# Two modulated transformer layers with attention, convolution, gated recurrence and feed-forward networks

A Trainium2 kernel in raw Bass, and a series of changes to it. Each change is traced through the code, then its result is given.

SP streams weight chunks into the two slots of `raw`, Scalar copies each chunk into `w_hi`, and Vector's `split_lo` subtracts the two to form `w_lo`. The tensor engine's `product` then runs three matmuls per k-tile and column range on the high and low parts into the PSUM views `G[0]` and `G[1]`. Chunk number 2 * `half` + `j` is counted in `s_raw`, `s_hi`, `s_lo` and `s_gemm`, and SP refills a slot of `raw` once `s_lo` shows that the earlier chunk of that slot has been split. GpSimd builds the attention bias `bx` head by head, ordered against Vector's maxima by `s_bx` and `s_mx`. Each engine runs its own program, and every order between engines comes from semaphores.

## The inputs

The reference program's inputs, by name, type and shape:

~~~text
x: float32 [1, 512, 1024]
c: float32 [1, 1024]
ctx: float32 [1, 256, 1024]
c_ctx: float32 [1024]
ada_w: float32 [2, 1024, 6144]
ada_b: float32 [2, 6144]
norm_mix_g: float32 [2, 1024]
norm_ffn_g: float32 [2, 1024]
ffn_w_gate: float32 [2, 1024, 2816]
ffn_w_up: float32 [2, 1024, 2816]
ffn_w_down: float32 [2, 2816, 1024]
ab_w_in: float32 [1, 1024, 2560]
na_q_norm_g: float32 [1, 64]
na_k_norm_g: float32 [1, 64]
na_rpb: float32 [1, 8, 15, 31]
conv_w: float32 [1, 31, 512]
conv_b: float32 [1, 512]
conv_ln_g: float32 [1, 512]
conv_ln_b: float32 [1, 512]
ab_w_out: float32 [1, 1024, 1024]
ml_w_in: float32 [1, 1024, 3104]
ml_conv_w: float32 [1, 5, 1024]
ml_conv_b: float32 [1, 1024]
ml_gate_b: float32 [1, 32]
ml_norm_g: float32 [1, 1024]
ml_w_out: float32 [1, 1024, 1024]
~~~

## The kernel

This version passes the check below. Parts that the changes do not touch are left out, as marked.

~~~python
import concourse.bass as bass
from concourse import mybir
from contextlib import ExitStack
import numpy as np
D = 1024
KT = D // 128
LAT, CTX = 512, 256
T = LAT + CTX
F = 2816
FT = F // 128
GD_END = 59
GROUPS = ((0, 8), (8, 8), (16, 6))
GRID = 64
ROWS = LAT // GRID
WIN = 16
TAPS = 31
MTAPS = 5
EPS = 1e-6
BIG = 1e30
CH = LAT // 128
NC = T // 128
R_V = 0
R_AB = R_V + 4
R_O0 = R_AB + 16
R_F0 = R_O0 + 8
R_ML = R_F0 + 2 * FT + 24
R_GATE = R_ML + 16
R_O1 = R_GATE + 8
R_F1 = R_O1 + 8
NR = R_F1 + 2 * FT + 24
SM = {}
# ... lines 32 to 37 left out
NSM = _at
CN = {}
# ... lines 40 to 44 left out
NCN = _at
KB_OFF = (0, 64, 192, 320, 448)
VSLOT = {1: 0, 2: 1, 3: 2, 5: 3, 6: 4, 0: 5, 4: 6}
VPIECES = ((1, 64, 128), (2, 192, 128), (3, 320, 128), (5, 512, 128), (6, 640, 128), (0, 0, 64), (4, 448, 64))
# ... lines 49 to 55 left out
def program(nc, A, out):
    f32, f32r = mybir.dt.float32, mybir.dt.float32r
    ACT, ALU, AX = mybir.ActivationFunctionType, mybir.AluOpType, mybir.AxisListType
    ctx = ExitStack()
    with ctx:
        def sb(name, shape, dt=f32):
            return ctx.enter_context(nc.sbuf_tensor(name, shape, dt))
        def sem(name):
            return ctx.enter_context(nc.semaphore(name))
        X = sb("X", [128, KT, T])
        h_hi, h_lo = sb("h_hi", [128, KT, T], f32r), sb("h_lo", [128, KT, T], f32r)
        c_hi, c_lo = sb("c_hi", [128, KT, T], f32r), sb("c_lo", [128, KT, T], f32r)
        raw = sb("raw", [128, 2, 1024])
        w_hi, w_lo = sb("w_hi", [128, 2, KT, 128], f32r), sb("w_lo", [128, 2, KT, 128], f32r)
        adaw = sb("adaw", [128, 2, 1024])
        small = sb("small", [128, NSM])
        const = sb("const", [128, NCN])
        mod = sb("mod", [128, 96, 2])
        amod = sb("amod", [128, 4, KT, 2])
        sT = sb("sT", [128, KT, 32])
        NSCR = 11000
        scr = sb("scr", [128, NSCR])
        PS = ctx.enter_context(nc.psum_tensor("PS", [128, 8, 512], f32))
        PSf = PS[:, :, :].rearrange("p b n -> p (b n)")
        G = [PSf[:, 0:1024], PSf[:, 1024:2048]]
        x_spill = nc.dram_tensor("x_spill", (128, KT, LAT), f32, kind="Internal").ap()
        def cn(name):
            return const[:, CN[name][0]:CN[name][1]]
        def sm(name, i, n=1):
            return small[:, SM[name][0] + i:SM[name][0] + i + n]
# ... lines 86 to 107 left out
        braw, at = carve(Xf, at, ROWS, 8, 32)
        assert at <= KT * T
        Vt, at = carve(scr, 0, 7, 512)
        bx, at = carve(scr, at, 448 + 512 + 448)
# ... lines 112 to 121 left out
        BX = (0, 448, 960)
# ... lines 123 to 125 left out
        kw, at = carve(Xf, at, 2, NC, 128)
        assert at <= KT * T
        vaug, at = carve(scr, 0, 2, NC, 129)
        qpad, at = carve(scr, at, LAT + 4)
# ... lines 130 to 167 left out
        wg_raw = Eb[:, 0:256]
        wg_hi, wg_lo = (v[:, 0, 0:256].rearrange("p (k n) -> p k n", k=KT) for v in (c_hi, c_lo))
        s_raw = [sem("raw0_loaded"), sem("raw1_loaded")]
        s_hi, s_lo, s_gemm = sem("w_hi_ready"), sem("w_lo_ready"), sem("product_done")
        s_gf = [sem("psum0_free"), sem("psum1_free")]
        s_small, s_x, s_const = sem("small_loaded"), sem("x_loaded"), sem("const_loaded")
# ... lines 174 to 192 left out
        s_rel = sem('relu_done')
        s_PTa, s_rr = sem("probsT_full_ready"), sem("rsum_inverse")
        s_spill, s_back = sem("x_spilled"), sem("x_back")
        s_gw, s_wgh, s_wgl, s_g1, s_g2 = sem("gatew_loaded"), sem("gatew_hi"), sem("gatew_lo"), sem("gate_pe"), sem("gate_dve")
        s_g3 = sem("gate_act")
        s_pad, s_mcv, s_sil, s_rot, s_rope = sem("padded"), sem("mconv_step"), sem("silu_ready"), sem("rot_done"), sem("rope_step")
        s_kT, s_kw, s_vt1, s_vtp, s_va = sem("k_transposed"), sem("kw_ready"), sem("vt_ready"), sem("vt_transposed"), sem("vaug_ready")
        s_su, s_st = sem("update_done"), sem("state_step")
        s_kq, s_rs2, s_R, s_E2, s_ib, s_qi = (sem("kq_done"), sem("rsel_ready"), sem("R_done"), sem("E_ready"),
                                              sem("inter_ready"), sem("qi_ready"))
        s_km, s_Pm, s_num, s_den, s_hs, s_ha = (sem("kqm_ready"), sem("pm_ready"), sem("num_done"), sem("den_step"),
                                                sem("head_out"), sem("head_sum"))
        s_rn, s_rna, s_hn = sem("rms_act"), sem("rms_dve"), sem("head_normed")
        s_hT, s_og, s_otmp, s_ohi, s_ocat = (sem("headT_done"), sem("o_sigmoid"), sem("o_tmp"), sem("o_hi"), sem("ocat_ready"))
        s_out = sem("out_stored")
        block = ctx.enter_context(nc.Block())
        NORM_T = (T, T, T, LAT)
        def norm_cols(w):
            return ((0, 0, LAT), (1, LAT, T)) if NORM_T[w] == T else ((0, 0, LAT),)
        @block.sync
        def _(sp):
            sp.dma_start(small[:], A["small"]).then_inc(s_small, 16)
            scr_w = scr[:, 0:8192].rearrange("p (a n) -> p a n", a=8)
            for i in range(2):
                sp.dma_start(scr_w[:, 4 * i:4 * i + 4], A["ada"][4 * i:4 * i + 4].rearrange("a p n -> p a n"))\
                  .then_inc(s_ada0[i], 16)
            sp.dma_start(X[:], A["xT"]).then_inc(s_x, 16)
            sp.dma_start(const[:], A["const"]).then_inc(s_const, 16)
            for i in range(2, 4):
                sp.wait_ge(s_adm, 4 * (i - 1))
                sp.dma_start(scr_w[:, 4 * i - 8:4 * i - 4], A["ada"][4 * i:4 * i + 4].rearrange("a p n -> p a n"))\
                  .then_inc(s_ada0[i], 16)
            for r in range(2):
                sp.dma_start(raw[:, r], A["w"][r]).then_inc(s_raw[r], 16)
            with sp.Fori(1, NR // 2) as i:
                r = sp.snap(2 * i)
                for j in range(2):
                    src = A["w"][bass.ds(sp.snap(r + j), 1)].rearrange("a p n -> p (a n)")
                    sp.wait_ge(s_lo, r + (j - 1))
                    sp.dma_start(raw[:, j], src).then_inc(s_raw[j], 16)
        @block.gpsimd
        def _(pool):
            pool.wait_ge(s_h, 8)
            for v in (glu[:], bx[:]):
                nc.gpsimd.memset(v, 0.0).then_inc(s_zero, 1)
            for c in range(16):
                src = bass.AP(A["rpb"].tensor, 7 * 384 + 7 * 48 + 15 - c, [[384, 8], [-48, 64], [1, 32]])
                pool.dma_start(braw[8 * c:8 * c + 8].rearrange("p a h k -> p (a h) k"), src).then_inc(s_braw, 16)
            pool.wait_ge(s_braw, 256)
            pool.wait_ge(s_zero, 2)
            for H in range(8):
                if H:
                    pool.wait_ge(s_mx, 4 * H)
                for kind, first, k0, k1, kb0, kn, keep in (
                        (0, 256, 8, 16, 8, 8, "low"), (0, 320, 16, 24, 16, 16, None), (0, 320, 24, 32, 16, 16, "high"),
                        (1, 256, 0, 16, 0, 16, "low"), (1, 384, 16, 32, 16, 16, "high"),
                        (2, 256, 0, 8, 0, 16, "low"), (2, 256, 8, 16, 0, 16, None), (2, 384, 16, 24, 16, 8, "high")):
                    dst = bx[:, BX[kind] + first:BX[kind] + first + 8 * kn].rearrange("p (a k) -> p a k", a=8)
                    dst = dst[:, :, k0 - kb0:k1 - kb0]
                    src = braw[:, :, H, k0:k1]
                    if keep is None:
                        i = nc.gpsimd.tensor_copy(dst, src)
                    elif keep == "low":
                        i = nc.gpsimd.affine_select(out=dst, in_=src, compare_op=ALU.is_ge, fill=-BIG, base=8 * k0 + 7,
                                                    pattern=[[0, 8], [8, k1 - k0]], channel_multiplier=-1)
                    else:
                        i = nc.gpsimd.affine_select(out=dst, in_=src, compare_op=ALU.is_ge, fill=-BIG, base=120 - 8 * k0,
                                                    pattern=[[0, 8], [-8, k1 - k0]], channel_multiplier=1)
                    i.then_inc(s_bx, 1)
            pool.wait_ge(s_g2, GD_END)
            for n in range(16):
                H, d = n // 2, n % 2
                if n:
                    pool.wait_ge(s_R, n)
                row = nrow[0:48, d, None, :].to_broadcast([48, CH, 128])
                pick = ident[0:48, H:32:8][:, :, None].to_broadcast([48, CH, 128])
                nc.gpsimd.tensor_tensor(rsel[0:48].rearrange("p (c i) -> p c i", c=CH), row, pick, ALU.mult)\
                    .then_inc(s_rs2, 1)
        def split_hi(act, half, j, first=False):
            act.wait_ge(s_raw[j], 16 * half + 16)
            if not first:
                act.wait_ge(s_gemm, 2 * half + (j - 1))
            nc.scalar.activation(w_hi[:, j], raw[:, j].rearrange("p (k n) -> p k n", k=KT), ACT.Copy).then_inc(s_hi, 1)
        def split_lo(dve, half, j):
            dve.wait_ge(s_hi, 2 * half + (j + 1))
            nc.vector.tensor_tensor(w_lo[:, j], raw[:, j].rearrange("p (k n) -> p k n", k=KT),
                                    w_hi[:, j].bitcast(f32), ALU.subtract).then_inc(s_lo, 1)
        def product(pe, half, j, m_hi, m_lo, cols, k_tiles=KT, first=False, part=None):
            k0, k1 = part or (0, k_tiles)
            if k0 == 0:
                pe.wait_ge(s_lo, 2 * half + (j + 1))
                if not first:
                    pe.wait_ge(s_gf[j], half)
            n = 3 * k0
            for k in range(k0, k1):
                for w, m in ((w_hi, m_hi), (w_hi, m_lo), (w_lo, m_hi)):
                    n += 1
                    for a, b in cols:
                        last = nc.tensor.matmul(G[j][:, a:b], w[:, j, k], m[:, k, a:b],
                                                start=(n == 1), stop=(n == 3 * k_tiles))
            if k1 == k_tiles:
                last.then_inc(s_gemm, 1)
        BOTH = ((0, LAT), (LAT, T))
        ONLY = ((0, LAT),)
        SSA = PSf[:, 2048:2048 + T]
        SSB = PSf[:, 3072:3072 + T]
        ADP, ADM = PSf[:, 5 * 512:5 * 512 + 32], PSf[:, 0:16]
        PB, OB = (6, 2), (7, 3)
        ADQ = PSf[:, 5 * 512:5 * 512 + 8]
        ADA_UNIT = (0, 1, 2, 3, 5, 6, 7, 8)
        LAY_COLS = (BOTH, ONLY)
        SH1, SC1, G1, SH2, SC2, G2 = (8 * i for i in range(6))
        NORM_SH = (SH1, SH2, 48 + SH1, 48 + SH2)
        NORM_SC = (SC1, SC2, 48 + SC1, 48 + SC2)
        MOD_N = (1, 5, 17, 17)
        XUP = {1: R_O0 + 8, 2: R_ML, 3: R_O1 + 8}
        def attn_hi(act, hp, u):
            h, t, U = u // 6, u % 6, 12 * hp + u
            act.wait_ge(s_O, U + 1)
            dst, src = attn_views(c_hi, hp, h, t, U)
            nc.scalar.activation(dst, src, ACT.Copy).then_inc(s_ahi, 1)
# ... lines 314 to 329 left out
        def _(act):
            def ada_load(a):
                if a >= 18:
                    act.wait_ge(s_adm, a - 1)
                act.dma_start(adaw[:, a % 2], A["ada"][a]).then_inc(s_adl[a % 2], 16)
            def norm(w):
                cols = NORM_T[w]
                if w == 0:
                    act.wait_ge(s_x, 16)
                else:
                    for j in range(2):
                        act.wait_ge(s_gf[j], XUP[w] // 2)
                for k in range(KT):
                    n = 8 * w + k
                    if k >= 2:
                        act.wait_ge(s_nss, n - 1)
                    nc.scalar.activation(nt[:, k % 2, 0:cols], X[:, k, 0:cols], ACT.Square).then_inc(s_nsq, 1)
                act.wait_ge(s_nss, 8 * w + 8)
                nc.scalar.activation(nrs[:, 0:cols], SSA[:, 0:cols], ACT.Ln, scale=1.0 / D, bias=eps[:]).then_inc(s_nln, 1)
                act.wait_ge(s_nln, w + 1)
                nc.scalar.activation(nrs[:, 0:cols], nrs[:, 0:cols], ACT.Exp, scale=-0.5).then_inc(s_nrs, 1)
                act.wait_ge(s_amod, (1, 2, 4, 4)[w])
                na = 16 * w
                for k in range(KT):
                    n = 8 * w + k
                    act.wait_ge(s_nt, n + 1)
                    if k >= 2:
                        act.wait_ge(s_h, n - 1)
                    for s, a, b in norm_cols(w):
                        nc.scalar.activation(nt2[:, k % 2, a:b], nt[:, k % 2, a:b], ACT.Identity,
                                             scale=amod[:, w, k, s:s + 1],
                                             bias=mod[:, NORM_SH[w] + k, s:s + 1]).then_inc(s_naf, 1)
                        na += 1
                    act.wait_ge(s_naf, na)
                    nc.scalar.activation(h_hi[:, k, 0:cols], nt2[:, k % 2, 0:cols], ACT.Copy).then_inc(s_nhi, 1)
            def ffn(layer):
                cols = NORM_T[2 * layer]  if layer == 0 else LAT
                R = R_F0 if layer == 0 else R_F1
                for g, (f0, nf) in enumerate(GROUPS):
                    with act.Fori(0, nf) as i:
                        half = act.snap(i + R // 2)
                        n = act.snap(i + layer * FT + f0)
                        split_hi(act, half, 1)
                        act.wait_ge(s_gemm, 2 * half + 1)
                        act.wait_ge(s_gf[1], half)
                        nc.scalar.activation(sg[:, 0:cols], G[0][:, 0:cols], ACT.Silu).then_inc(s_gf[0], 1)
                        split_hi(act, half + 1, 0)
                        act.wait_ge(s_gf[1], half + 1)
                        nc.scalar.activation(c_hi[:, bass.ds(i, 1), 0:cols].rearrange("p a n -> p (a n)"),
                                             ftmp[:, 0:cols], ACT.Copy).then_inc(s_hhi, 1)
                    R += 2 * nf
                    last = 1 if (layer == 1 and g == 2) else 0
                    with act.Fori(0, 4 - last) as i:
                        half = act.snap(i + R // 2)
                        na = act.snap(4 * i + (48 + 16 * g))
                        if layer == 0:
                            for q in range(4):
                                src = A["ada"][bass.ds(act.snap(na + q), 1)].rearrange("a p n -> p (a n)")
                                if q == 0:
                                    act.wait_ge(s_adm, na)
                                act.dma_start(adaf[:, q], src).then_inc(s_adf[q], 16)
                        split_hi(act, half, 1)
                        split_hi(act, half + 1, 0)
                        if layer == 0:
                            act.wait_ge(s_adm, na + 4)
                            nc.scalar.activation(adr_f, PS[:, 4], ACT.Copy).then_inc(s_adr, 1)
                    if last:
                        split_hi(act, (NR - 2) // 2, 1)
                    R += 8
            def out_proj(layer):
                R = R_O0 if layer == 0 else R_O1
                with act.Fori(0, 4) as i:
                    half = act.snap(i + R // 2)
                    split_hi(act, half, 1)
                    split_hi(act, half + 1, 0)
# ... lines 405 to 430 left out
            for hp in range(4):
                r = R_AB + 4 * hp
                half = r // 2
                split_hi(act, half, 1)
# ... lines 435 to 538 left out
            def rms_rstd(hp):
                sq8 = ssq[:].rearrange("p h c -> p (h c)")
                act.wait_ge(s_rna, 4 * hp + 4)
                nc.scalar.activation(sq8, sq8, ACT.Ln, scale=1.0 / 128, bias=eps[:]).then_inc(s_rn, 1)
                act.wait_ge(s_rn, 2 * hp + 1)
                nc.scalar.activation(sq8, sq8, ACT.Exp, scale=-0.5).then_inc(s_rn, 1)
# ... lines 545 to 548 left out
            for hp in range(4):
# ... lines 550 to 564 left out
                for u in range(4):
                    n, h, d, H = 4 * hp + u, u // 2, u % 2, 2 * hp + u // 2
                    E = Eb[:]
# ... lines 568 to 606 left out
        def _(dve):
            V = nc.vector
            def norm(w):
                cols = NORM_T[w]
                if w == 0:
                    dve.wait_ge(s_x, 16)
                dve.wait_ge(s_nrs, w + 1)
                def scaled(k):
                    V.tensor_tensor(nt[:, k % 2, 0:cols], X[:, k, 0:cols], nrs[:, 0:cols], ALU.mult).then_inc(s_nt, 1)
                scaled(0)
                for k in range(KT):
                    n = 8 * w + k
                    if k + 1 < KT:
                        if k >= 1:
                            dve.wait_ge(s_nhi, n)
                        scaled(k + 1)
                    dve.wait_ge(s_nhi, n + 1)
                    V.tensor_tensor(h_lo[:, k, 0:cols], nt2[:, k % 2, 0:cols], h_hi[:, k, 0:cols].bitcast(f32),
                                    ALU.subtract).then_inc(s_h, 1)
            def mod_add(a, n, src):
                b = small[:, SM["ada_b"][0]:SM["ada_b"][1]]
                V.tensor_tensor(mod[:, a:a + n], src, b[:, a:a + n, None].to_broadcast([128, n, 2]), ALU.add)\
                    .then_inc(s_mod, 1)
            def gain(w, g):
                V.scalar_tensor_tensor(out=amod[:, w], in0=mod[:, NORM_SC[w]:NORM_SC[w] + 8], scalar=1.0,
                                       in1=g[:, :, None].to_broadcast([128, 8, 2]), op0=ALU.add, op1=ALU.mult)\
                    .then_inc(s_amod, 1)
# ... lines 634 to 641 left out
            def ffn(layer):
                cols = T if layer == 0 else LAT
                segs = norm_cols(2 * layer + 1) if layer == 0 else ((0, 0, LAT),)
                R = R_F0 if layer == 0 else R_F1
                for g, (f0, nf) in enumerate(GROUPS):
                    with dve.Fori(0, nf) as i:
                        half = dve.snap(i + R // 2)
                        n = dve.snap(i + layer * FT + f0)
                        split_lo(dve, half, 1)
                        split_lo(dve, half + 1, 0)
                        dve.wait_ge(s_gf[0], half + 1)
                        dve.wait_ge(s_gemm, 2 * half + 2)
                        V.tensor_tensor(ftmp[:, 0:cols], G[1][:, 0:cols], sg[:, 0:cols], ALU.mult).then_inc(s_gf[1], 1)
                        dve.wait_ge(s_hhi, n + 1)
                        V.tensor_tensor(c_lo[:, bass.ds(i, 1), 0:cols].rearrange("p a n -> p (a n)"), ftmp[:, 0:cols],
                                        c_hi[:, bass.ds(i, 1), 0:cols].bitcast(f32).rearrange("p a n -> p (a n)"),
                                        ALU.subtract).then_inc(s_hid, 1)
                    R += 2 * nf
                    last = 1 if (layer == 1 and g == 2) else 0
                    with dve.Fori(0, 4 - last) as i:
                        half = dve.snap(i + R // 2)
                        o = dve.snap(2 * i)
                        split_lo(dve, half, 1)
                        residual(half, 0, o, 48 * layer + G2, segs)
                        split_lo(dve, half + 1, 0)
                        residual(half, 1, o + 1, 48 * layer + G2, segs)
                        if layer == 0:
                            a = dve.snap(4 * i + (48 + 16 * g))
                            rnd = dve.snap(i + (12 + 4 * g))
                            dve.wait_ge(s_ads, rnd + 1)
                            b = small[:, SM["ada_b"][0]:SM["ada_b"][1]]
                            V.tensor_tensor(mod[:, bass.ds(a, 4)], ADQ.rearrange("p (a s) -> p a s", s=2),
                                            b[:, bass.ds(a, 4)][:, :, None].to_broadcast([128, 4, 2]), ALU.add)\
                                .then_inc(s_mod, 1)
                    if last:
                        half = (NR - 2) // 2
                        split_lo(dve, half, 1)
                        residual(half, 0, 6, 48 * layer + G2, segs)
                        residual(half, 1, 7, 48 * layer + G2, segs)
                    R += 8
            def out_proj(layer, segs):
                R = R_O0 if layer == 0 else R_O1
                with dve.Fori(0, 4) as i:
                    half = dve.snap(i + R // 2)
                    o = dve.snap(2 * i)
                    split_lo(dve, half, 1)
                    residual(half, 0, o, 48 * layer + G1, segs)
                    split_lo(dve, half + 1, 0)
                    residual(half, 1, o + 1, 48 * layer + G1, segs)
            V.memset(sT[:], 0.0).then_inc(s_sz, 1)
            V.memset(eps[:], EPS).then_inc(s_eps, 1)
            dve.wait_ge(s_small, 16)
            V.tensor_scalar(qg8[:], sm("q_g", 0), 0.125, None, ALU.mult).then_inc(s_q8, 1)
            dve.wait_ge(s_ads, 4)
            mod_add(0, 16, ADP.rearrange("p (a s) -> p a s", s=2))
            dve.wait_ge(s_mod, 1)
            gain(0, sm("mix_g", 0, 8))
            norm(0)
            split_lo(dve, 0, 0)
            for i in range(4):
                split_lo(dve, (i + 1) // 2, (i + 1) % 2)
                dve.wait_ge(s_vX, i + 1)
                V.tensor_copy(Vt[:, 0:5, 128 * i:128 * i + 128],
                              PSf[:, 2048:2048 + 640].rearrange("p (b f) -> p b f", b=5)).then_inc(s_v, 1)
                V.tensor_copy(Vt[0:64, 5:7, 128 * i:128 * i + 128],
                              PSf[0:64, 2048 + 640:2048 + 896].rearrange("p (b f) -> p b f", b=2)).then_inc(s_v, 1)
            dve.wait_ge(s_q8, 1)
            dve.wait_ge(s_zero, 2)
            cs = [0]
            def conv_steps(hp, n):
                for _ in range(n):
                    j = cs[0] - TAPS * hp
                    if j >= TAPS:
                        return
                    y, src, w = convy[:, hp], glu[:, j:j + 798], sm("conv_w", TAPS * hp + j)
                    if j:
                        dve.wait_ge(s_conv, cs[0])
                        V.scalar_tensor_tensor(out=y, in0=src, scalar=w, in1=y, op0=ALU.mult, op1=ALU.add)\
                            .then_inc(s_conv, 1)
                    else:
                        dve.wait_ge(s_gf[0], R_AB // 2 + 2 * hp + 2)
                        V.tensor_scalar(y, src, w, sm("conv_b", hp), ALU.mult, ALU.add).then_inc(s_conv, 1)
                    cs[0] += 1
            def attn_lo(hp, u):
                h, t, U = u // 6, u % 6, 12 * hp + u
                dve.wait_ge(s_ahi, U + 1)
                dst, src = attn_views(c_lo, hp, h, t, U)
                hi, _ = attn_views(c_hi, hp, h, t, U)
                V.tensor_tensor(dst, src, hi.bitcast(f32), ALU.subtract).then_inc(s_alo, 1)
            for hp in range(4):
                r = R_AB + 4 * hp
                half = r // 2
                split_lo(dve, half, 1)
                split_lo(dve, half + 1, 0)
                for x in range(2):
                    dve.wait_ge(s_rs, 2 * hp + x + 1)
                    g, rs, gn = G[x], rsb[:, x], (qg8[:], sm("k_g", 0))[x]
                    gr = g[:, 0:LAT].rearrange("p (a c) -> p a c", a=ROWS)
                    rr = rs[:, 0:LAT].rearrange("p (a c) -> p a c", a=ROWS)
                    def scale(dst, a, b):
                        return V.scalar_tensor_tensor(out=dst, in0=a, scalar=gn, in1=b, op0=ALU.mult, op1=ALU.mult)
                    if x == 0:
                        scale(qB[:, 0:LAT].rearrange("p (c a) -> p a c", a=ROWS), gr, rr)
                        scale(qB[:, LAT:T], g[:, LAT:T], rs[:, LAT:T]).then_inc(s_gf[x], 1)
                    else:
                        for b, n in enumerate((8, 16, 16, 16, 8)):
                            c0 = (0, 8, 24, 40, 56)[b]
                            scale(kB[:, KB_OFF[b]:KB_OFF[b] + 8 * n].rearrange("p (a c) -> p a c", a=ROWS),
                                  gr[:, :, c0:c0 + n], rr[:, :, c0:c0 + n])
                        scale(kB[:, LAT:T], g[:, LAT:T], rs[:, LAT:T]).then_inc(s_gf[x], 1)
                split_lo(dve, half + 1, 1)
                dve.wait_ge(s_gf[1], half + 2)
                if hp:
                    dve.wait_ge(s_conv, TAPS * hp)
                V.tensor_tensor(glu[:, 15:15 + LAT], G[0][:, 0:LAT], sgm[:, 0:LAT], ALU.mult)
                V.tensor_tensor(glu[:, 557:557 + CTX], G[0][:, LAT:T], sgm[:, LAT:T], ALU.mult).then_inc(s_gf[0], 1)
                split_lo(dve, half + 2, 0)
                def biased_max(u):
                    h, t, U = u // 6, u % 6, 12 * hp + u
                    H = 2 * hp + h
                    nk = 256 + sum(b[2] for b in key_blocks(t)[2:])
                    m, ng = atmp[:, U % 2:U % 2 + 1], atmp[:, 2 + U % 2:3 + U % 2]
                    dve.wait_ge(s_S, U + 1)
                    if t < 4:
                        dve.wait_ge(s_bx, 8 * (H + 1))
                        if U >= 2:
                            dve.wait_ge(s_Tr, U - 1)
                        kind = (0, 1, 1, 2)[t]
                        V.tensor_tensor_reduce(out=Pb[:, U % 2, 0:nk], in0=PS[:, 4 + U % 2, 0:nk],
                                               in1=bx[:, BX[kind]:BX[kind] + nk], scale=1.0, scalar=-3e38,
                                               op0=ALU.add, op1=ALU.max, accum_out=m).then_inc(s_mx, 1)
                        dve.wait_ge(s_mx, 4 * H + t + 1)
                        V.tensor_scalar(ng, m, -1.0, None, ALU.mult).then_inc(s_neg, 1)
                    else:
                        V.tensor_reduce(out=ng, in_=PS[:, 4 + U % 2, 0:nk], axis=AX.X, op=ALU.max, negate=True)\
                            .then_inc(s_neg, 1)
                biased_max(0)
                for u in range(12):
                    t, U = u % 6, 12 * hp + u
                    if u < 11:
                        biased_max(u + 1)
                    nk = 256 + sum(b[2] for b in key_blocks(t)[2:])
                    rinv = atmp[:, 6 + U % 2:7 + U % 2]
                    dve.wait_ge(s_E, U + 1)
                    V.reciprocal(rinv, atmp[:, 4 + U % 2:5 + U % 2]).then_inc(s_rr, 1)
                    dve.wait_ge(s_rr, U + 1)
                    V.tensor_scalar(Pb[:, U % 2, 0:nk], Pb[:, U % 2, 0:nk], rinv, None, ALU.mult).then_inc(s_Pn, 1)
                    conv_steps(hp, 3 if u < 7 else 2)
                    if u >= 2:
                        attn_lo(hp, u - 2)
                attn_lo(hp, 10)
                attn_lo(hp, 11)
                dve.wait_ge(s_ads, 6 + 2 * hp)
                mod_add(16 + 8 * hp, 8, ADM.rearrange("p (a s) -> p a s", s=2))
            assert cs[0] == 4 * TAPS
            dve.wait_ge(s_mod, 5)
            gain(1, sm("ffn_g", 0, 8))
            dve.wait_ge(s_lns, 1)
            for i in range(4):
                for y, m in ((convy[:, i, 0:LAT], SSA[:, 0:LAT]), (convy[:, i, 542:798], SSA[:, LAT:T])):
                    V.scalar_tensor_tensor(out=y, in0=m, scalar=-1.0 / 512, in1=y, op0=ALU.mult, op1=ALU.add)\
                        .then_inc(s_lnd, 1)
            dve.wait_ge(s_lnd, 8)
            dve.wait_ge(s_lna, 2)
            for i in range(4):
                if i >= 2:
                    dve.wait_ge(s_lna, 2 * i)
                for (a, b), y in (((0, LAT), convy[:, i, 0:LAT]), ((LAT, T), convy[:, i, 542:798])):
                    V.tensor_tensor(lnt[:, i % 2, a:b], y, lnm[:, 0, a:b], ALU.mult).then_inc(s_lnd, 1)
                dve.wait_ge(s_lna, 2 * i + 4)
                V.tensor_tensor(c_lo[:, 4 + i], lnm[:, 1], c_hi[:, 4 + i].bitcast(f32), ALU.subtract).then_inc(s_cat, 1)
            dve.wait_ge(s_x, 32)
            out_proj(0, norm_cols(0))
            norm(1)
            ffn(0)
            dve.wait_ge(s_mod, 17)
            gain(2, sm("mix_g", 8, 8))
            gain(3, sm("ffn_g", 8, 8))
            norm(2)
            dve.wait_ge(s_wgh, 1)
            V.tensor_tensor(wg_lo.rearrange("p k n -> p (k n)"), wg_raw,
                            wg_hi.rearrange("p k n -> p (k n)").bitcast(f32), ALU.subtract).then_inc(s_wgl, 1)
            g2 = [0]
            def step(i):
                g2[0] += 1
                i.then_inc(s_g2, 1)
                dve.wait_ge(s_g2, g2[0])
            def dch(v):
                return v.rearrange("p (d c h) -> p d c h", d=2, c=NC)
            dve.wait_ge(s_g1, 1)
            step(V.tensor_tensor(gall[:], PS[:, 4, 0:192].rearrange("p (c n) -> p c n", c=NC),
                                 gb[:, None, :].to_broadcast([128, NC, 32]), ALU.add))
            fg = gall[:, :, 16:32]
            b0 = bb[:, 0].rearrange("p (c n) -> p c n", c=NC)
            step(V.scalar_tensor_tensor(out=b0, in0=fg, scalar=-1.0, in1=fg, op0=ALU.mult, op1=ALU.min))
            dve.wait_ge(s_g3, 2)
            for d in range(2):
                i = V.scalar_tensor_tensor(out=lf[:, d], in0=fg[:, :, 8 * d:8 * d + 8], scalar=0.0,
                                           in1=b0[:, :, 8 * d:8 * d + 8], op0=ALU.min, op1=ALU.subtract)
            step(i)
            dve.wait_ge(s_g1, 2)
            step(V.tensor_copy(bb[:].rearrange("p a n -> p (a n)"), PS[:, 5, 0:192]))
            step(V.tensor_tensor(dch(ga[:]), gall[:, :, 0:16].rearrange("p c (d h) -> p d c h", d=2), dch(bb[:, 0]),
                                 ALU.subtract))
            dve.wait_ge(s_g1, 3)
            step(V.tensor_copy(arow[0:48].rearrange("p a n -> p (a n)"), PS[0:48, 6, 0:256]))
            step(V.tensor_reduce(out=mx48[0:48], in_=arow[0:48], axis=AX.X, op=ALU.max))
            for d in range(2):
                step(V.tensor_tensor_scan(cmrow[0:48, d], arow[0:48, d], arow[0:48, d], -3e38, ALU.max, ALU.max))
            for d in range(2):
                step(V.tensor_scalar(dM[0:48, d], ident[0:48, 0:48], mx48[0:48, d:d + 1], None, ALU.mult))
            dve.wait_ge(s_g1, 4)
            step(V.tensor_copy(gM, PS[:, 7, 0:96]))
            step(V.tensor_copy(gcm[:].rearrange("p a n -> p (a n)"), PS[:, 7, 96:192]))
            ORDER = ((4, 5, 0, 1, 2, 3), (5, 4, 3, 2, 1, 0))
            def at8(v, d, c):
                return v[:, 48 * d + 8 * c:48 * d + 8 * c + 8]
            for d in range(2):
                step(V.memset(at8(mB, d, ORDER[d][0]), 0.0))
            for s in range(NC):
                for d in range(2):
                    c = ORDER[d][s]
                    step(V.tensor_tensor(at8(mA, d, c), at8(mB, d, c), at8(gM, d, c), ALU.max))
# ... lines 865 to 870 left out
            step(V.tensor_tensor(ge[:, 0], bb[:, 1], mB, ALU.add))
            step(V.tensor_tensor(ge[:, 0], ge[:, 0], mA, ALU.subtract))
            step(V.tensor_tensor(ge[:, 1], bb[:, 1], ga, ALU.add))
            step(V.tensor_tensor(ge[:, 1], ge[:, 1], mA, ALU.subtract))
            step(V.tensor_tensor(ge[:, 2], bb[:, 0], rcol, ALU.add))
            step(V.tensor_scalar(nga, ga, -1.0, None, ALU.mult))
# ... lines 877 to 890 left out
            def chain(i, sm_, n):
                n[0] += 1
                i.then_inc(sm_, 1)
                dve.wait_ge(sm_, n[0])
            def finish(n):
                hp, h, d = n // 4, n % 4 // 2, n % 2
                H = 2 * hp + h
# ... lines 898 to 923 left out
            def rms_apply(hp):
# ... lines 925 to 928 left out
                dve.wait_ge(s_hn, 2 * hp + 2)
            split_lo(dve, R_ML // 2, 1)
            for hp in range(4):
                r = R_ML + 4 * hp
                half = r // 2
                for x, (pad, y, n) in enumerate(((qpad, qs, LAT), (kpad, ks, LAT + 4 + CTX))):
# ... lines 935 to 943 left out
                    if hp == 0:
                        split_lo(dve, half + 1, x)
                if hp:
                    rms_squares(hp - 1)
# ... lines 948 to 970 left out
                for d in range(2):
                    if d:
                        dve.wait_ge(s_su, 2 * hp + 2)
                    for s in range(NC - 1):
# ... lines 975 to 981 left out
                        chain(i, s_st, st)
                split_lo(dve, half + 2, 0)
                if hp < 3:
                    split_lo(dve, half + 2, 1)
                if hp:
                    rms_apply(hp - 1)
                for u in range(4):
# ... lines 989 to 1005 left out
                    if u == 2 and hp < 3:
                        split_lo(dve, half + 3, 0)
                finish(4 * hp + 3)
                if hp < 3:
                    split_lo(dve, half + 3, 1)
            rms_squares(3)
            rms_apply(3)
            for o in range(8):
                r = R_GATE + o
                split_lo(dve, (r + 1) // 2, (r + 1) % 2)
                dve.wait_ge(s_hT, o + 1)
                dve.wait_ge(s_gf[o % 2], r // 2 + 1)
# ... lines 1018 to 1022 left out
                dve.wait_ge(s_ohi, o + 1)
                V.tensor_tensor(c_lo[:, o, 0:LAT], qi[:, o % 2], c_hi[:, o, 0:LAT].bitcast(f32), ALU.subtract)\
                    .then_inc(s_ocat, 1)
            dve.wait_ge(s_back, 16)
# ... lines 1027 to 1030 left out
        def _(pe):
            MM = nc.tensor.matmul
            def norm(w):
                for k in range(KT):
                    n = 8 * w + k
                    pe.wait_ge(s_nsq, n + 1)
                    for _, a, b in norm_cols(w):
                        last = MM(SSA[:, a:b], ones, nt[:, k % 2, a:b], start=(k == 0), stop=(k == KT - 1))
                    last.then_inc(s_nss, 1)
            def ada_row(w, bank, q):
                for k in range(KT):
                    g = 32 * (k % 4)
                    last = MM(PS[g:g + 32, bank, 128 * q:128 * q + 128], sT[:, k], w[:, 128 * k:128 * k + 128],
                              start=(k < 4), stop=(k >= 4))
                last.then_inc(s_adm, 1)
            def ada_sums(adr, dst):
                for q in range(4):
                    last = MM(dst[:, 2 * q:2 * q + 2], adr[:, 128 * q:128 * q + 128], cn("fold"), start=True, stop=True)
                last.then_inc(s_ads, 1)
            def ffn(layer):
                cols = LAY_COLS[layer]
                R = R_F0 if layer == 0 else R_F1
                for g, (f0, nf) in enumerate(GROUPS):
                    with pe.Fori(0, nf) as i:
                        half = pe.snap(i + R // 2)
                        product(pe, half, 0, h_hi, h_lo, cols)
                        product(pe, half, 1, h_hi, h_lo, cols)
                    R += 2 * nf
                    pe.wait_ge(s_hid, layer * FT + f0 + nf)
                    with pe.Fori(0, 4) as i:
                        half = pe.snap(i + R // 2)
                        na = pe.snap(i + 4 * g)
                        for j in range(2):
                            product(pe, half, j, c_hi, c_lo, cols, nf)
                            if layer == 0 and j == 0:
                                pe.wait_ge(s_adr, na + 12)
                                for q in range(4):
                                    pe.wait_ge(s_adf[q], 16 * na + 16)
                                    ada_row(adaf[:, q], 4, q)
                            elif layer == 0:
                                pe.wait_ge(s_adr, na + 13)
                                pe.wait_ge(s_mod, na + 5)
                                ada_sums(adr_f, ADQ)
                    R += 8
            def out_proj(layer):
                R = R_O0 if layer == 0 else R_O1
                with pe.Fori(0, 4) as i:
                    half = pe.snap(i + R // 2)
                    for j in range(2):
                        product(pe, half, j, c_hi, c_lo, LAY_COLS[layer])
# ... lines 1081 to 1101 left out
            for hp in range(4):
                r = R_AB + 4 * hp
                half = r // 2
                if hp:
# ... lines 1106 to 1200 left out
            for c in range(NC):
                for k in range(KT):
                    for n, (x, w) in enumerate(((h_hi, wg_hi), (h_lo, wg_hi), (h_hi, wg_lo))):
                        last = MM(PS[:, 4, 32 * c:32 * c + 32], x[:, k, 128 * c:128 * c + 128], w[:, k],
                                  start=(k == 0 and n == 0), stop=(k == KT - 1 and n == 2))
            last.then_inc(s_g1, 1)
            pe.wait_ge(s_g2, 3)
# ... lines 1208 to 1226 left out
            ORDER = ((4, 5, 0, 1, 2, 3), (5, 4, 3, 2, 1, 0))
            STEP = ((2, 3, 4, 5), (5, 4, 3, 2))
# ... lines 1229 to 1274 left out
                def maxima(n):
                    pe.wait_ge(s_rs2, n + 1)
                    MM(PS[:, 5], ones[0:48, :], rsel[0:48], start=True, stop=True).then_inc(s_R, 1)
# ... lines 1278 to 1320 left out
def _chunks(w, tiles):
    K, N = w.shape
    v = w.reshape(K // 128, 128, N // 128, 128).transpose(2, 1, 0, 3).reshape(N // 128, 128, K)
    return v[np.asarray(tiles)]
def _ffn_chunks(wg, wu, wd):
    out = []
    g, u = _chunks(wg, range(FT)), _chunks(wu, range(FT))
    for f0, nf in GROUPS:
        out.append(np.stack([g[f0:f0 + nf], u[f0:f0 + nf]], 1).reshape(2 * nf, 128, 1024))
        d = _chunks(wd[128 * f0:128 * (f0 + nf)], range(KT))
        out.append(np.pad(d, ((0, 0), (0, 0), (0, 1024 - 128 * nf))))
    return out
def _columns(v):
    return np.ascontiguousarray(v.reshape(-1, 128).T)
def _layout(i):
# ... lines 1336 to 1348 left out
    small = np.concatenate([
# ... lines 1350 to 1354 left out
        _columns(f["ml_conv_b"]), _columns(f["ml_norm_g"]),
        np.stack([f["c"][0].reshape(KT, 128), f["c_ctx"].reshape(KT, 128)], 2).transpose(1, 0, 2).reshape(128, 16),
    ], 1)
    assert small.shape == (128, NSM)
    rpb = np.pad(f["na_rpb"][0][::-1, ::-1].transpose(1, 0, 2), ((0, 0), (0, 0), (8, 9)))
    xT = np.concatenate([f["x"][0], f["ctx"][0]]).T.reshape(KT, 128, T).transpose(1, 0, 2)
    return {
        "w": w, "small": small, "rpb": rpb, "xT": xT, "const": _constants(),
        "ada": np.concatenate([_chunks(f["ada_w"][l], range(48)) for l in range(2)]),
        "gate_w": ml[:, 3072:].reshape(KT, 128, 32).transpose(1, 0, 2).reshape(128, 256),
        "gate_b": f["ml_gate_b"][0],
    }
# ... lines 1367 to 1383 left out
def kernel(**inputs):
# ... lines 1385 to 1388 left out
    for name, v in _layout(inputs).items():
        a = np.ascontiguousarray(v)
        arrays[f"in_{name}"] = a
        A[name] = nc.dram_tensor(f"in_{name}", a.shape, mybir.dt.from_np(a.dtype), kind="ExternalInput").ap()
    out = nc.dram_tensor("out_x", (128, KT, LAT), mybir.dt.float32, kind="ExternalOutput").ap()
# ... lines 1394 to 1398 left out
~~~

## The check

Each version is built for the chip and then run in the instruction-level simulator with its race detector on. The run must end, and the outputs must be finite and agree with the reference within bounds. A version can fail by a data race (a PSUM bank conflict among them), a semaphore race, a deadlock, NaN or inf, wrong values, a read of memory that it has not written, or a refusal by the build. The simulator fills memory that was never written with NaN and refuses most reads of bytes that still belong to an earlier tile.

## Change 1, to the kernel above

~~~diff
--- before.py
+++ after.py
@@ -240,7 +240,19 @@
                 pool.dma_start(braw[8 * c:8 * c + 8].rearrange("p a h k -> p (a h) k"), src).then_inc(s_braw, 16)
             pool.wait_ge(s_braw, 256)
             pool.wait_ge(s_zero, 2)
+            def split_lo(half, j):
+                pool.wait_ge(s_hi, 2 * half + (j + 1))
+                nc.gpsimd.tensor_tensor(w_lo[:, j], raw[:, j].rearrange("p (k n) -> p k n", k=KT),
+                                        w_hi[:, j].bitcast(f32), ALU.subtract).then_inc(s_lo, 1)
             for H in range(8):
+                if H % 2:
+                    half = R_AB // 2 + H - 1
+                    if H == 1:
+                        pool.wait_ge(s_lo, R_AB + 1)
+                    split_lo(half, 1)
+                    split_lo(half + 1, 0)
+                    split_lo(half + 1, 1)
+                    split_lo(half + 2, 0)
                 if H:
                     pool.wait_ge(s_mx, 4 * H)
                 for kind, first, k0, k1, kb0, kn, keep in (
@@ -731,8 +743,6 @@
             for hp in range(4):
                 r = R_AB + 4 * hp
                 half = r // 2
-                split_lo(dve, half, 1)
-                split_lo(dve, half + 1, 0)
                 for x in range(2):
                     dve.wait_ge(s_rs, 2 * hp + x + 1)
                     g, rs, gn = G[x], rsb[:, x], (qg8[:], sm("k_g", 0))[x]
@@ -755,7 +765,6 @@
                     dve.wait_ge(s_conv, TAPS * hp)
                 V.tensor_tensor(glu[:, 15:15 + LAT], G[0][:, 0:LAT], sgm[:, 0:LAT], ALU.mult)
                 V.tensor_tensor(glu[:, 557:557 + CTX], G[0][:, LAT:T], sgm[:, LAT:T], ALU.mult).then_inc(s_gf[0], 1)
-                split_lo(dve, half + 2, 0)
                 def biased_max(u):
                     h, t, U = u // 6, u % 6, 12 * hp + u
                     H = 2 * hp + h
@@ -811,6 +820,7 @@
                 dve.wait_ge(s_lna, 2 * i + 4)
                 V.tensor_tensor(c_lo[:, 4 + i], lnm[:, 1], c_hi[:, 4 + i].bitcast(f32), ALU.subtract).then_inc(s_cat, 1)
             dve.wait_ge(s_x, 32)
+            dve.wait_ge(s_lo, R_O0 + 1)
             out_proj(0, norm_cols(0))
             norm(1)
             ffn(0)
~~~

The change has GpSimd issue four `split_lo` calls at each odd `H`, removes three of Vector's `split_lo` calls from the attention loop, and adds waits on `s_lo` at `R_AB + 1` and `R_O0 + 1`. Two things are to be checked: whether GpSimd's waits on `s_hi` and `s_mx` form no cycle with Vector, and whether each `w_lo` half is written and counted in `s_lo` exactly once.

At each odd `H` the four splits stand before `pool.wait_ge(s_mx, 4 * H)`, so the last `s_mx` wait that GpSimd has passed is that of the even `H`, eight maxima per earlier head pair. The kernel above had Vector itself wait for these `s_hi` counts ahead of `biased_max(0)`, so they need no maximum of the current pair. No cycle forms.

Number chunks as 2 * `half` + `j`. Vector splits 0 to 4 before the loop, GpSimd splits 5, 6, 7 and 8 at `H == 1`. Vector's loop still holds `split_lo(dve, half + 1, 1)`; with `half` = 2 this is chunk 7 again, and its own wait is for `s_hi` at 8. GpSimd's split of chunk 7 is the eighth increment of `s_lo`, and SP's load of chunk 9 into `raw[:, 1]` waits for `r + (j - 1)` = 8.

That load therefore starts without regard to Vector, which may still be scaling q and k and reads `raw[:, 1]` afterwards. The same instruction also rewrites `w_lo[:, 1]` unordered and counts chunk 7 a second time, but its operand is read first: a data race on `raw`.

Verdict: it fails with a data race.

Result: the version failed with a data race.

~~~text
RaceCondition: Single-core race (core 0)
READ(raw) without proper synchronization with prior op WRITE(raw) that updates raw1_loaded to 80, but this READ only waited on raw1_loaded >= 64. The prior op is SDMA packets on HWDGE queue of SP (qSPDynamicHW) engines 0,1,2,3,4,5,6,7,8,9,10,11,12,13,14,15 (#16 on engine 0).
Prior Instruction I-85 :  SP DMACopy out=[dt.float32@raw_set+1024:[[2048, 128], [1, 1024]], R64[SP_bcreg0_lo:SP_bcreg0_hi]] in=[dt.float32@in_w_set:R[SP_tmp_83][[1024, 128], [1, 1024]], R64[SP_bcreg0_lo:SP_bcreg0_hi]] queue=qSPDynamicHW mode=Copy oob_is_err=True cce_op=AluOpType.bypass single_packet=False ant_dge_precooked=True  update:S[raw1_loaded]+=16
[cut]
~~~

## Change 2, to the kernel above

~~~diff
--- before.py
+++ after.py
@@ -240,7 +240,19 @@
                 pool.dma_start(braw[8 * c:8 * c + 8].rearrange("p a h k -> p (a h) k"), src).then_inc(s_braw, 16)
             pool.wait_ge(s_braw, 256)
             pool.wait_ge(s_zero, 2)
+            def split_lo(half, j):
+                pool.wait_ge(s_hi, 2 * half + (j + 1))
+                nc.gpsimd.tensor_tensor(w_lo[:, j], raw[:, j].rearrange("p (k n) -> p k n", k=KT),
+                                        w_hi[:, j].bitcast(f32), ALU.subtract).then_inc(s_lo, 1)
             for H in range(8):
+                if H % 2:
+                    half = R_AB // 2 + H - 1
+                    if H == 1:
+                        pool.wait_ge(s_lo, R_AB + 1)
+                    split_lo(half, 1)
+                    split_lo(half + 1, 0)
+                    split_lo(half + 1, 1)
+                    split_lo(half + 2, 0)
                 if H:
                     pool.wait_ge(s_mx, 4 * H)
                 for kind, first, k0, k1, kb0, kn, keep in (
@@ -731,8 +743,6 @@
             for hp in range(4):
                 r = R_AB + 4 * hp
                 half = r // 2
-                split_lo(dve, half, 1)
-                split_lo(dve, half + 1, 0)
                 for x in range(2):
                     dve.wait_ge(s_rs, 2 * hp + x + 1)
                     g, rs, gn = G[x], rsb[:, x], (qg8[:], sm("k_g", 0))[x]
@@ -749,13 +759,11 @@
                             scale(kB[:, KB_OFF[b]:KB_OFF[b] + 8 * n].rearrange("p (a c) -> p a c", a=ROWS),
                                   gr[:, :, c0:c0 + n], rr[:, :, c0:c0 + n])
                         scale(kB[:, LAT:T], g[:, LAT:T], rs[:, LAT:T]).then_inc(s_gf[x], 1)
-                split_lo(dve, half + 1, 1)
                 dve.wait_ge(s_gf[1], half + 2)
                 if hp:
                     dve.wait_ge(s_conv, TAPS * hp)
                 V.tensor_tensor(glu[:, 15:15 + LAT], G[0][:, 0:LAT], sgm[:, 0:LAT], ALU.mult)
                 V.tensor_tensor(glu[:, 557:557 + CTX], G[0][:, LAT:T], sgm[:, LAT:T], ALU.mult).then_inc(s_gf[0], 1)
-                split_lo(dve, half + 2, 0)
                 def biased_max(u):
                     h, t, U = u // 6, u % 6, 12 * hp + u
                     H = 2 * hp + h
@@ -811,6 +819,7 @@
                 dve.wait_ge(s_lna, 2 * i + 4)
                 V.tensor_tensor(c_lo[:, 4 + i], lnm[:, 1], c_hi[:, 4 + i].bitcast(f32), ALU.subtract).then_inc(s_cat, 1)
             dve.wait_ge(s_x, 32)
+            dve.wait_ge(s_lo, R_O0 + 1)
             out_proj(0, norm_cols(0))
             norm(1)
             ffn(0)
~~~

The change moves the attention loop's four `split_lo` calls per head pair from Vector to GpSimd at odd `H`, with waits on `s_lo` at `R_AB + 1` and `R_O0 + 1`. Two things are to be checked: whether the increments of `s_lo` by the two engines are ordered at both handovers, and whether GpSimd reaches each split without a cycle through `s_mx`, `s_bx` and `s_hi`.

Number chunks as 2 * `half` + `j`. Before the attention loop Vector splits chunks 0 to 4, which brings `s_lo` to 5, and GpSimd's first increment stands behind `pool.wait_ge(s_lo, R_AB + 1)`, also 5. GpSimd then splits 5–8, 9–12, 13–16 and 17–20 at `H` = 1, 3, 5, 7. These 16 increments give 21 = `R_O0 + 1`, for which Vector waits before its next split. Count c + 1 thus always means that chunk c is done, and both handovers are ordered. A slot of `w_lo` is free by then, because `split_hi` waited on `s_gemm` for the product two chunks back.

The splits of pair `hp` stand after the wait for `s_mx` at 8 * `hp`, which earlier pairs supply, and before the odd head's `s_mx` wait. Bias for the even head is already issued. Vector formerly waited for the same `s_hi` counts itself, ahead of the pair's `biased_max(0)`, so none depends on this pair's maxima. The odd head's bias follows the splits and waits for no maximum past the even head's. No cycle closes.

Verdict: it passes the check.

Result: the version passed the check.

## Change 3, on top of change 2

~~~diff
--- before.py
+++ after.py
@@ -819,7 +819,6 @@
                 dve.wait_ge(s_lna, 2 * i + 4)
                 V.tensor_tensor(c_lo[:, 4 + i], lnm[:, 1], c_hi[:, 4 + i].bitcast(f32), ALU.subtract).then_inc(s_cat, 1)
             dve.wait_ge(s_x, 32)
-            dve.wait_ge(s_lo, R_O0 + 1)
             out_proj(0, norm_cols(0))
             norm(1)
             ffn(0)
~~~

The change removes Vector's wait for `s_lo` to reach `R_O0 + 1` before `out_proj(0, norm_cols(0))`. Two things are to be checked: whether Vector's remaining waits place GpSimd's last increment of `s_lo` before Vector's first one in `out_proj`, and whether the first `product` of `out_proj` can pass its `s_lo` wait only after GpSimd has written `w_lo[:, 0]`.

GpSimd's last split is `split_lo(half + 2, 0)` at `H` = 7 with `half` = 8, which is chunk 20 in the numbering 2 * `half` + `j`. After it on the same queue come the eight bias writes that raise `s_bx` from 56 to 64. The GPSIMD page of the Trainium skill states that a core begins the next instruction when its share of the current one is finished, and that an instruction completes when all eight cores are done. A count of 64 thus implies a finished split. Vector's `biased_max` waits `dve.wait_ge(s_bx, 8 * (H + 1))`, 64 for head 7, inside the last head pair. Its first increment in `out_proj` therefore follows GpSimd's last.

The first `product` of `out_proj` has `half` = 10 and `j` = 0, and waits for `s_lo` at 21. Vector supplied 5 increments before GpSimd began, and GpSimd supplies 16 in queue order, for chunks 5 to 20. Vector's chunk 21 can only be the twenty-second. Count 21 is thus the write of chunk 20 into `w_lo[:, 0]`, the bytes this product reads.

Verdict: it passes the check.

Result: the version passed the check.
